# A change to a kernel

A Trainium2 kernel in raw Bass. Each change is traced through the code before it is run; then its result is given, and at the end why.

## The inputs

From the reference program:

~~~python
D_MODEL = 2048
BATCH = 1
SEQ = 128
DEPTH = 1
DEC_BATCH = 1
DEC_SEQ = 512
PAST_LEN = 128
GRID_W = 64
N_MOD = 6
EPS = 1e-6
DN_HEADS = 8
DN_DK = 128
DN_DV = 128
DN_CHUNK = 64
CONV_K = 3
QK_W = DN_HEADS * DN_DK
V_W = DN_HEADS * DN_DV
GM_GROUPS = 8
GM_CH = 128
GM_WIDTH = GM_GROUPS * GM_CH
GM_CHUNK = 128
N_IN = 2 * QK_W + 2 * V_W + 4 * DN_HEADS + 2 * GM_WIDTH + 2 * D_MODEL
PEER_HEADS = 8
PEER_NKEYS = 128
PEER_EXPERTS = PEER_NKEYS * PEER_NKEYS
PEER_DKEY = 256
PEER_TOPK = 16
PEER_TOKEN_BLOCK = 128
kernel_name = "hybrid_deltanet_gmlp_peer_diffusion_step"
_drawn_inputs = setup_inputs
def setup_inputs(seed: int = 0) -> dict:
    key = jax.random.key(seed)
    ks = jax.random.split(key, 32)
    f32 = jnp.float32
    L, D = DEPTH, D_MODEL
    nrm = lambda k, shape, scale: jax.random.normal(k, shape, f32) * scale
    dt = jnp.exp(jax.random.uniform(ks[11], (L, 2, DN_HEADS), f32, np.log(1e-3), np.log(1e-1)))
    return {
        'x_prompt': nrm(ks[0], (BATCH, SEQ, D), 1.0),
        'x_sample': nrm(ks[1], (DEC_BATCH, DEC_SEQ, D), 1.0),
        'state_delta': nrm(ks[2], (DEC_BATCH, DEPTH, 2, DN_HEADS, DN_DK, DN_DV), DN_DK ** -0.5),
        'c': nrm(ks[3], (DEC_BATCH, D), 1.0),
        'c_ctx': nrm(ks[4], (D,), 1.0),
        'w_mod': nrm(ks[5], (L, D, N_MOD * D), D ** -0.5),
        'b_mod': nrm(ks[6], (L, N_MOD * D), 0.02),
        'norm_mix': 1.0 + nrm(ks[7], (L, D), 0.02),
        'w_in': nrm(ks[8], (L, D, N_IN), D ** -0.5),
        'conv_w': nrm(ks[9], (L, CONV_K, 2 * QK_W + V_W), CONV_K ** -0.5),
        'dn_a_log': jnp.log(jax.random.uniform(ks[10], (L, 2, DN_HEADS), f32, 1.0, 16.0)),
        'dn_dt_bias': dt + jnp.log(-jnp.expm1(-dt)),
        'dn_norm': 1.0 + nrm(ks[12], (L, DN_DV), 0.02),
        'gm_norm': 1.0 + nrm(ks[13], (L, GM_WIDTH), 0.02),
        'gm_w_s': nrm(ks[14], (L, GM_GROUPS, GM_CHUNK, GM_CHUNK), GM_CHUNK ** -0.5),
        'gm_b_s': 1.0 + nrm(ks[15], (L, GM_GROUPS, GM_CHUNK), 0.02),
        'w_branch_a': nrm(ks[16], (L, V_W, D), V_W ** -0.5),
        'w_branch_b': nrm(ks[17], (L, GM_WIDTH, D), GM_WIDTH ** -0.5),
        'w_out': nrm(ks[18], (L, D, D), D ** -0.5),
        'norm_ffn': 1.0 + nrm(ks[19], (L, D), 0.02),
        'peer_w_query': nrm(ks[20], (L, D, PEER_HEADS, PEER_DKEY), D ** -0.5),
        'peer_sub_keys': nrm(ks[21], (L, PEER_HEADS, 2, PEER_NKEYS, PEER_DKEY // 2), (PEER_DKEY // 2) ** -0.5),
        'peer_u': nrm(ks[22], (L, PEER_EXPERTS, D), D ** -0.5),
        'peer_v': nrm(ks[23], (L, PEER_EXPERTS, D), PEER_HEADS ** -0.5),
        'norm_final': 1.0 + nrm(ks[24], (D,), 0.02),
    }
def setup_inputs(seed=0):
    import zlib
    import numpy as np
    out = dict(_drawn_inputs(seed))
    spreads = {}
    factors = {'dn_norm': 22.505,
     'gm_norm': 20.016,
     'gm_b_s': 22.832,
     'norm_ffn': 10.89,
     'norm_final': 8.146}
    for name, (base, spread) in spreads.items():
        noise = np.random.default_rng([zlib.crc32(name.encode()), seed]).standard_normal(out[name].shape)
        drawn = base * np.exp(spread * noise) if base else spread * noise
        out[name] = __import__('jax').numpy.asarray(drawn.astype(out[name].dtype))
    for name, factor in factors.items():
        out[name] = (out[name] * factor).astype(out[name].dtype)
    return out
~~~

## The kernel

This version passes the check below. Parts that the changes do not touch are left out, as marked.

~~~python
import math
from contextlib import ExitStack
import numpy as np
import concourse.bass as bass
from concourse import mybir
from concourse.alu_op_type import AluOpType as ALU
ACT = mybir.ActivationFunctionType
AX_X = mybir.AxisListType.X
F32 = mybir.dt.float32
I32 = mybir.dt.int32
U32 = mybir.dt.uint32
P = 128
# ... lines 13 to 23 left out
COL = 512
# ... lines 25 to 32 left out
M_FIRST = 2 * D // COL
# ... lines 34 to 195 left out
def mod_tile(pe, t, m):
    n, kq = m // 4, m % 4
    pe.wait_ge(t.mod_full[m % 3], 16 * (m // 3 + 1))
    if kq == 0:
        after(pe, t.mod_copied, n)
    modulate(pe, t.ps[:, 6, :], t, 4 * kq, t.mod_slot[m % 3], kq == 0, kq == 3).then_inc(t.mod_used, 1)
# ... lines 202 to 287 left out
                                       op0=ALU.mult, op1=ALU.add).then_inc(t.rows_used, 1)
    else:
        nc.vector.tensor_scalar(total, rows, seg.weight[:, p:p + 1], None, ALU.mult).then_inc(t.rows_used, 1)
def use_rows(dve, nc, t, rows):
    for e in rows:
        slot, full, landed = t.place[e]
        dve.wait_ge(full, landed)
        if turns(t, e):
            weigh(dve, nc, t, e)
        use_row(dve, nc, t, e, slot)
def gelu_rows(act, nc, t, rows):
    for e in rows:
        if turns(t, e):
            seg, _, _ = of_row(t, e)
            act.wait_ge(t.rows_used, e)
            nc.scalar.activation(seg.dots, seg.dots, ACT.Gelu_apprx_tanh).then_inc(t.gelu_done, 1)
def modulation(nc, t, a):
    groups = M_FIRST
    tiles = 4 * groups
    x = [t.m[:, DD:DD + D]] + [t.m[:, C + i * D:C + (i + 1) * D] for i in range(NB - 1)]
    normed = x[0:1] + [t.m[:, o:o + D] for o in (DD + D, DD + 2 * D, DD + 3 * D, E + D)]
    c, l = t.group[:2]
    turns_at = {24: range(0, 2), 25: range(2, 4), 26: range(4, 6), 27: range(6, 8), 28: range(8, 11), 29: range(11, 14),
                30: range(14, 16)}
    lat_kept, ctx_kept, input_turned = (t.sem("mo_" + n) for n in ("lat_kept", "ctx_kept", "input_turned"))
    row_enc = t.m[0:2, BG:BG + (NB - 1) * D // 2].rearrange("p (b n) -> p b n", b=NB - 1)
    which = t.m[0:2, BG + 4096:BG + 4096 + P]
    col_enc = t.m[:, BG + 5120:BG + 5120 + D // 2]
    part = [t.m[:, E + i * COL:E + (i + 1) * COL] for i in range(2)]
    bias = t.m[:, E + 1024:E + 1024 + 2 * KD]
    cond_in, pos_in, small_done, sel_step = (t.sem("mo_" + n) for n in ("cond_in", "pos_in", "small_done", "sel_step"))
    copied, turned, row_ps, row_read, rows_in = (t.sem("mo_" + n) for n in (
        "copied", "turned", "row_ps", "row_read", "rows_in"))
    x_done, sumsq, rstd, xn_done, biased = (t.sem("mo_" + n) for n in ("x_done", "sumsq", "rstd", "xn_done", "biased"))
    ss, root, inv = t.stat[:, 48:53], t.stat[:, 53:58], t.stat[:, 58:63]
    with nc.Block() as block:
        @block.sync
        def _(sp):
            sp.dma_start(t.cond[:], a["cond"]).then_inc(cond_in, 16)
            sp.dma_start(t.ident[:], a["c_ident"]).then_inc(cond_in, 16)
            for n in range(tiles):
                load_tile(sp, t, a["w_mod"], n, n)
            for n in range(4):
                load_tile(sp, t, a["w_qkv"], tiles + n, n)
        @block.scalar
        def _(act):
            act.wait_ge(cond_in, 32)
            act.wait_ge(small_done, 1)
            nc.scalar.activation(t.scond[:, :, 0:2], t.cond[:], ACT.Silu).then_inc(small_done, 1)
            act.dma_start(row_enc, a["c_row_enc"]).then_inc(pos_in, 16)
            act.dma_start(which, a["c_which"]).then_inc(pos_in, 16)
            act.dma_start(col_enc, a["c_col_enc"]).then_inc(pos_in, 16)
            for b in range(NB):
                act.dma_start(x[b], a["x"][b]).then_inc(rows_in, 16)
            act.dma_start(t.tri[:], a["c_tri"]).then_inc(t.x_in, 16)
            act.dma_start(t.small[:, 1:33], a["c_small"]).then_inc(t.x_in, 16)
            act.dma_start(t.small[:, 33:34], a["dn_norm"]).then_inc(t.x_in, 16)
            act.dma_start(t.cw[:], a["conv_w"]).then_inc(t.x_in, 16)
            act.dma_start(t.gate_const[:, 0:16], a["a_log"].partition_broadcast(P)).then_inc(t.x_in, 16)
            act.dma_start(t.gate_const[:, 16:32], a["dt_bias"].partition_broadcast(P)).then_inc(t.x_in, 16)
            act.dma_start(t.stat[:, 32:48], a["norm_mix"]).then_inc(t.x_in, 16)
            act.dma_start(bias, a["b_mod_t"]).then_inc(t.x_in, 16)
            def copy(n):
                tile_done(act, t, 4 * n + 3)
                after(act, turned, n - 1)
                nc.scalar.activation(part[n % 2], t.ps[:, n % 2, :], ACT.Copy).then_inc(copied, 1)
            for b in range(NB):
                copy(b)
                if b:
                    act.wait_ge(row_read, 2 * b)
                    act.wait_ge(x_done, b)
                else:
                    act.wait_ge(rows_in, 16 * NB)
                nc.scalar.activation(t.ps[:, 4:8, :].rearrange("p a n -> p (a n)"), x[b],
                                     ACT.Square, accum_out=ss[:, b:b + 1]).then_inc(sumsq, 1)
                act.wait_ge(sumsq, b + 1)
            act.wait_ge(rstd, 1)
            nc.scalar.activation(root, root, ACT.Sqrt).then_inc(rstd, 1)
            for n in range(NB, groups):
                copy(n)
# ... lines 368 to 374 stand in the diff
            nc.scalar.activation(t.gate_const[:, 0:16], t.gate_const[:, 0:16], ACT.Exp).then_inc(t.init, 1)
        @block.tensor
        def _(pe):
            def turn(n):
                pe.wait_ge(copied, n + 1)
                for j in range(4):
                    o = 2 * (4 * n + j)
                    mm = pe.matmul(t.ps[:, 2, o:o + 2], part[n % 2][:, j * P:(j + 1) * P], t.sel[:, 0:2],
                                   start=True, stop=True)
                mm.then_inc(turned, 1)
            def encode(i):
                if i == 0:
                    pe.wait_ge(pos_in, 48)
                else:
                    pe.wait_ge(row_read, i)
                pe.matmul(t.ps[:, 3, :], which, row_enc[:, i // 2, i % 2 * COL:(i % 2 + 1) * COL],
                          start=True, stop=True).then_inc(row_ps, 1)
            def turn_input(k):
                pe.wait_ge(xn_done, NB)
                after(pe, lat_kept, k - 1)
                after(pe, ctx_kept, k - 1)
                for b in range(NB):
                    out = t.ps[:, 4 + k % 2, (b - 1) * P:b * P] if b else t.ps[:, 6 + k % 2, 0:P]
                    mm = pe.transpose(out, normed[b][:, k * P:(k + 1) * P], t.ident[:])
                mm.then_inc(input_turned, 1)
            pe.wait_ge(small_done, 2)
            pe.wait_ge(sel_step, 3)
            for n in range(groups):
                after(pe, copied, n - 1)
                for kq in range(4):
                    tile_full(pe, t, 4 * n + kq)
                    mm = modulate(pe, t.ps[:, n % 2, :], t, 4 * kq, tile_slot(t, 4 * n + kq), kq == 0, kq == 3)
                    mm.then_inc(t.tile_done, 1)
                    if 13 <= 4 * n + kq < 21:
# ... lines 409 to 415 stand in the diff
        def _(dve):
            nc.vector.memset(t.scond[:], 0.0).then_inc(small_done, 1)
            nc.vector.memset(t.ones[:], 1.0).then_inc(t.init, 1)
            nc.vector.memset(t.eps, EPS).then_inc(t.init, 1)
            nc.vector.memset(t.q_log, -0.5 * math.log(P)).then_inc(t.init, 1)
            dve.wait_ge(cond_in, 32)
            nc.vector.tensor_tensor(t.sel[:], t.ident[:, 0:32], t.ident[:, 32:64], ALU.add).then_inc(sel_step, 1)
            for j in (2, 3):
                dve.wait_ge(sel_step, j - 1)
                nc.vector.tensor_tensor(t.sel[:], t.sel[:], t.ident[:, 32 * j:32 * j + 32], ALU.add).then_inc(sel_step, 1)
            dve.wait_ge(rows_in, 16 * NB)
            dve.wait_ge(pos_in, 48)
            for b in range(1, NB):
                for i in range(2):
                    dve.wait_ge(row_ps, 2 * b + i - 1)
                    cols = x[b][:, i * COL:(i + 1) * COL]
                    nc.vector.tensor_tensor(cols, t.ps[:, 3, :], cols, ALU.add).then_inc(row_read, 1)
                nc.vector.tensor_tensor(x[b][:, D // 2:D], x[b][:, D // 2:D], col_enc, ALU.add).then_inc(x_done, 1)
            dve.wait_ge(sumsq, NB)
            nc.vector.tensor_scalar(root, ss, 1.0 / D, EPS, ALU.mult, ALU.add).then_inc(rstd, 1)
            dve.wait_ge(rstd, 2)
            nc.vector.reciprocal(inv, root).then_inc(rstd, 1)
            dve.wait_ge(rstd, 3)
            for b in range(NB):
                nc.vector.tensor_scalar(normed[b], x[b], inv[:, b:b + 1], None, ALU.mult).then_inc(xn_done, 1)
            for k in range(KD):
                dve.wait_ge(input_turned, k + 1)
                nc.vector.tensor_copy(c.h[:, k, :], t.ps[:, 6 + k % 2, 0:P]).then_inc(ctx_kept, 1)
            dve.wait_ge(turned, groups)
            dve.wait_ge(t.x_in, 16 * 8)
            for i, out in ((0, t.shift1), (1, t.scale1)):
                nc.vector.tensor_tensor(out[:], t.ps[:, 2, 2 * KD * i:2 * KD * (i + 1)].rearrange("p (k c) -> p k c", c=2),
                                        wide(bias[:, KD * i:KD * (i + 1)], 2), ALU.add).then_inc(biased, 1)
            dve.wait_ge(biased, 2)
            nc.vector.scalar_tensor_tensor(out=t.scale1[:], in0=t.scale1[:], scalar=1.0, in1=wide(t.stat[:, 32:48], 2),
                                           op0=ALU.add, op1=ALU.mult).then_inc(t.init, 1)
        @block.gpsimd
        def _(pool):
            pool.wait_ge(row_read, 2 * (NB - 1))
            pool.wait_ge(x_done, NB - 1)
            pool.wait_ge(t.tile_done, tiles - 3)
            for m in range(3):
                mod_load(pool, t, a, m)
    t.tiles += tiles
def qkv(nc, t, a, g, block):
    nt, nb, ctx = g.nt, g.nb, g.ctx
    h, heads = g.h, g.heads
    y = [g.d(i * nt, nt) for i in range(2)]
    s = [g.d((2 + i) * nt, nt) for i in range(2)]
    sq, norm = g.d(4 * nt, nt), g.d(5 * nt, nt)
    wg = g.d(6 * nt, KD * 32).rearrange("p (k n) -> p k n", k=KD)
    gate_part = g.d(6 * nt + KD * 32, nt)
    blocks = slice(g.first, g.first + nb)
    beta, log_decay, beg, gl = (x[:, blocks, :] for x in (t.beta, t.log_decay, t.beg, t.g))
    consts_in, conv_step, psum_read, silu_done, sq_done, norm_ps, norm_step, qk_done, gates_ps, gates = (
        t.sem("qk_" + n) for n in ("consts_in", "conv_step", "psum_read", "silu_done", "sq_done", "norm_ps", "norm_step",
                                   "qk_done", "gates_ps", "gates"))
    first_staged, scaled = t.sem("qk_first_staged"), t.sem("qk_scaled")
    tiles, normed = 3 * H, 2 * H
    behind = take(t, [0] * tiles if ctx else [2] + [4, 5] * 10 + [4, 2, 0], 6)
    q, sums, raws = (18, 5, 4) if ctx else (4, 6, 7)
    raw = t.ps[:, raws, 0:32 * nb].rearrange("p (b n) -> p b n", b=nb)
    @block.sync
    def _(sp):
        sp.dma_start(wg.rearrange("p k n -> p (k n)"), a["w_gates"]).then_inc(consts_in, 16)
        sp.dma_start(g.d(4096, 2304), a["c_masks"]).then_inc(consts_in, 16)
        for n in range(4, tiles):
            load_tile(sp, t, a["w_qkv"], n, n)
        sp.wait_ge(consts_in, 32)
    @block.gpsimd
    def _(pool):
        for n in range(tiles):
            if ctx:
                mod_feed(pool, t, a, n)
            else:
                if 1 <= n <= normed:
                    pool.wait_ge(norm_step, 2 * n)
                    nc.gpsimd.tensor_tensor(heads[:, n - 1, :], s[(n - 1) % 2], norm, ALU.mult).then_inc(qk_done, 1)
                if n == 0:
                    pool.wait_ge(t.index_done, 2)
                gather_rows(pool, nc, t, a, behind, n)
# ... lines 497 to 1008 left out
def branches(nc, t, a, g, block):
# ... lines 1010 to 1065 left out
    def _(pe):
        def turn(n):
            after(pe, oT_read, n - 1)
            pe.wait_ge(o_staged, n + 1)
            for b in range(nb):
                mm = pe.transpose(t.ps[:, 4 + n % 2, b * P:(b + 1) * P], staged[n % 2][:, b], t.ident[:])
            mm.then_inc(oT_ps, 1)
# ... lines 1073 to 1084 left out
        for n in range(H):
# ... lines 1086 to 1090 left out
            turn(n)
            if ctx:
                spare(m0 + n)
        for c in range(2):
            for kq in range(4):
                tile_full(pe, t, H + 4 * c + kq)
                for b in range(nb):
                    if kq == 0 and c == 0:
                        pe.wait_ge(z_read, H)
                    if kq == 0 and c == 1:
                        pe.wait_ge(oT_read, H)
                    for kk in range(4):
                        k = 4 * kq + kk
                        mm = pe.matmul(t.ps[:, 4 * c + b, :], h[:, k, b * P:(b + 1) * P],
                                       tile_slot(t, H + 4 * c + kq)[:, kk * COL:(kk + 1) * COL],
                                       start=(k == 0), stop=(k == KD - 1))
                    if kq == 3 and b < nb - 1:
# ... lines 1108 to 1307 left out
def merge_one(nc, t, a, g, block):
# ... lines 1309 to 1319 left out
    def _(sp):
        n = 0
        for c in range(4):
            for name, tiles in weights:
                for kq in range(tiles):
                    if n >= 4:
                        load_tile(sp, t, a[name], n, tiles * c + kq)
# ... lines 1327 to 1340 left out
    def _(pe):
        def turn(c):
            pe.wait_ge(sum_done, c + 1)
            after(pe, merged_done, c - 1)
            for k in range(4):
                mm = pe.transpose(t.ps[:, 4 + c % 2, k * P:(k + 1) * P], row_part[:, k * P:(k + 1) * P], t.ident[:])
            mm.then_inc(turned, 1)
# ... lines 1348 to 1350 left out
        for c in range(4):
            for s, (x, tiles) in enumerate(((h, 4), (g.on, 2), (h, 4), (g.gm, 2))):
# ... lines 1353 to 1355 left out
                for kq in range(tiles):
                    tile_full(pe, t, n)
                    for kk in range(4):
                        k = 4 * kq + kk
# ... lines 1360 to 1363 left out
                if c and s == 0:
                    turn(c - 1)
# ... lines 1366 to 1370 left out
        turn(3)
# ... lines 1372 to 1425 left out
def output_projection(nc, t, a, g, block):
# ... lines 1427 to 1521 left out
    def _(pe):
        if last:
            pe.wait_ge(t.part_step, KD)
        def part_products(c, kq, b):
            if kq == 0 and c >= 2:
                pe.wait_ge(part_done, nb * (c - 2) + b + 1)
            for kk in range(4):
                k = 4 * kq + kk
                mm = pe.matmul(t.ps[:, 4 * (c % 2) + b, :], merged[:, k, b * P:(b + 1) * P],
                               tile_slot(t, 4 * c + kq)[:, kk * COL:(kk + 1) * COL],
# ... lines 1532 to 1534 left out
            elif kq == 3:
                mm.then_inc(bank_done, 1)
        for c in range(3 if last else 4):
            for kq in range(4):
                tile_full(pe, t, 4 * c + kq)
                if ctx and c == 0 and kq >= 2:
                    pe.wait_ge(t.merged_done, kq + 1)
                for b in range(nb):
                    part_products(c, kq, b)
        if last:
            for b in range(nb):
                for kq in range(4):
                    if b == 0:
                        tile_full(pe, t, 12 + kq)
                    part_products(3, kq, b)
# ... lines 1550 to 1900 left out
def experts(nc, t, a, block):
# ... lines 1902 to 1931 left out
    slot_of, fill, before, last_in, fills = [], [], [], [None] * 4, [0] * 4
# ... lines 1933 to 1995 left out
    def _(pe):
# ... lines 1997 to 2025 left out
        def turn(q):
            pe.wait_ge(folded, max(8, 4 * q + 4))
            after(pe, joined, 2 * (q - 1))
            for i, (low, n) in enumerate(((0, P), (P, P - SPARE))):
                for c in range(4 * q, 4 * q + 4):
                    mm = pe.transpose(t.ps[0:n, turn_banks[q % 2][i], c % 4 * P:(c % 4 + 1) * P],
                                      kept[:, c, low:low + n], t.ident[:])
            mm.then_inc(turned, 1)
# ... lines 2034 to 2047 left out
        def add_rows(h):
            n = 2 * HALF * h + HALF
            for first, w in passes[h]:
# ... lines 2051 to 2057 left out
                for s in range(HALF):
# ... lines 2059 to 2071 left out
                    if h and first == 8 and s in (16, 32):
                        turn(s // 16 - 1)
                    if h and first == 12 and s == 40:
                        turn(2)
# ... lines 2076 to 2091 left out
        turn(3)
# ... lines 2093 to 2370 left out
def row_tiles(w):
    n, kq = w.shape[1] // COL, w.shape[0] // (4 * P)
    return np.ascontiguousarray(w.reshape(kq, 4, P, n, COL).transpose(3, 0, 2, 1, 4)).reshape(kq * n, P, TILE)
# ... lines 2374 to 2446 left out
~~~

## The check

Each version is built for the chip and then run in the instruction-level simulator with its race detector on. The run must end, and the outputs must be finite and agree with the reference within bounds. A version can fail by a data race, a semaphore race, a deadlock, NaN or inf, wrong values, a read of memory that it has not written, or a refusal by the build. The simulator fills memory that was never written with NaN and refuses most reads of bytes that still belong to an earlier tile.

## Change 1, to the kernel above

~~~diff
--- before.py
+++ after.py
@@ -368,7 +368,7 @@
                 for k in range(8 * (n - NB), min(8 * (n - NB) + 8, KD)):
                     act.wait_ge(input_turned, k + 1)
                     nc.scalar.activation(l.h[:, k, :], t.ps[:, 4 + k % 2, :], ACT.Copy).then_inc(lat_kept, 1)
-                if n == groups - 2:
+                if n == groups - 1:
                     for b in range(1, NB):
                         act.dma_start(t.x_rows[b], x[b]).then_inc(t.x_spilled, 16)
             act.wait_ge(t.x_in, 16 * 8)
@@ -409,7 +409,9 @@
                         encode(4 * n + kq - 13)
                     for k in turns_at.get(4 * n + kq, ()):
                         turn_input(k)
-                if n:
+                    if n == groups - 1 and kq == 1:
+                        turn(n - 1)
+                if 0 < n < groups - 1:
                     turn(n - 1)
             turn(groups - 1)
         @block.vector
~~~

### Trace

1. Hunks, in order.
 - Hunk 1, scalar queue: the spill of `x[b]`, b = 1..NB-1, into `t.x_rows[b]` (`t.x_spilled`, +16 each) moves from n == groups-2 to n == groups-1.
 - Hunk 2, tensor queue: inside the kq loop, `turn(n - 1)` is issued at n == groups-1, kq == 1. It reads `part[(n-1) % 2]` and `t.sel`, writes PSUM bank 2, waits on `copied` and increments `turned`.
 - Hunk 2, second part: the trailing call is now guarded by `0 < n < groups - 1`. `turn(groups - 1)` stays.

2. Numbers. D = 2048 and COL = 512 give groups = M_FIRST = 8 and tiles = 32. `x` is one slice plus NB-1, and `normed` has 1 + 4 entries, so NB = 5. The pairs in `turns_at` run to k = 15, so KD = 16.

3. Is every turn still issued once and in order? n = 0: none. n = 1..6: turn(0)..turn(5) after kq = 3. n = 7: turn(6) after tile 29. Then turn(7). That is 8 increments in the same order from one engine, so `turned` values keep their meaning. ACT's `after(act, turned, n - 1)` for copy(7) asks for 6, meaning turn(5). DVE's `dve.wait_ge(turned, groups)` still gets 8.

4. Can turn(6) read `part[0]` too early? It begins with `pe.wait_ge(copied, n + 1)`, so copied >= 7, i.e. copy(6) finished. copy(7) writes `part[1]` and no copy(8) exists, so nothing overwrites `part[0]` beneath it within this block.

5. Could that wait at tile 29 close a cycle? On ACT:
 - n = 5 does copy(5), then keeps k = 0..7, which PE turns at tiles 24..27.
 - copy(6) needs tile 27 done and turned >= 5, which is turn(4), issued at the end of n = 5.
 - Then ACT keeps k = 8..15.
 On PE, the end of n = 6 issues turn(5), which wants copied >= 6, from copy(5). At tile 28, turn_input(10) waits lat_kept >= 9, and lat_kept 9 is k = 8, kept after copy(6) in ACT's stream. PE has therefore already depended on copy(6) before tile 29. The new wait adds nothing that lies ahead of PE.

6. The rest of n = 7: tile 29 does turn_input(11..13) and then turn(6). Tile 30 does turn_input(14, 15), needing lat_kept 13 and 14 and ctx_kept likewise, produced by ACT and DVE from input_turned already issued. Tile 31 finishes. ACT reaches copy(7) after k = 15, with tile 31 done; turn(7) follows. No cycle appears. The bodies of `after` and `tile_done` are left out, but their use is unchanged.

7. PSUM: bank 1 holds the open group of n = 7, between kq = 1 and kq = 2, when turn(6) runs. Does its start=True harm it? Per the Trainium skill's PSUM page, a first_mm clears bits only in the bank it writes. turn(6) writes bank 2, columns 48..55, each as a single start/stop product, so bank 1 keeps its bits. Columns 0..47 in bank 2 lose bits, not data, and nothing accumulates there. The only printed reader of bank 2 is DVE after turned >= 8, so there is no cross-engine overlap on that bank either.

8. Operands of turn(6) are the same slices as before. `t.sel` is covered by `pe.wait_ge(sel_step, 3)` before the loop. The parameter n of `turn` is local, and its `mm` too; `mm.then_inc(t.tile_done, 1)` has already been attached.

9. Spill, sources: does x[1..4] hold final values, and does it stay intact? ACT waited `act.wait_ge(x_done, b)` for b up to 4 in the square loop, so the DVE writes are seen. Between the old place and the new one ACT runs only copy(7), writing `part[1]`. In the old text that copy followed the DMA issue without a completion wait, and copy(5) already wrote the same bytes before it. `normed[1..4]` are separate slices, written before input_turned 16.

10. Could Pool's `mod_load` overwrite x before the later spill? Its waits are row_read 8, x_done 4 and tile_done 29. None involves x_spilled, before or after the change, and the old spill came only after input_turned 16 at tile 30. An overlap would have been unordered in the passing version too, and the printed waits name the encoding buffers' consumers. The slot addresses are left out.

11. Later consumers: no printed wait inside this block reads `x_spilled`, so no cycle arises. Its total stays 64. The spill is known finished through its semaphore, and the old spill could also be outstanding at block end; the waits in later phases are in omitted lines.

12. Weighing: the riskiest access is turn(6)'s earlier read of `part[0]` amid bank 1's open group, closed by `pe.wait_ge(copied, n + 1)` and by the separate bank 2. The later spill leaves a small residual doubt in hidden lines. The forecast is a pass.

Verdict before the run: it passes the check (chance of passing: 93 in 100).

### Result

The version passed the check. It also gave the right result on a Trainium2 chip.

## Why change 1 passed

A near version deadlocked:

~~~text
DeadlockException: Deadlock detected!
simulate(): machine quiescent with 52 timeline(s) still parked — deadlock:
  core 0 I-151: parked on SemWait { wait: SyncWait { sync_type: semaphore, id: 143, ant_name: Some("mo_row_read"), wait_mode: sem_ge_imm, wait_value: Some(2), wait_reg: None }, receive_overhead_ns: 4 }
  core 0 I-313: parked on SemWait { wait: SyncWait { sync_type: semaphore, id: 140, ant_name: Some("mo_copied"), wait_mode: sem_ge_imm, wait_value: Some(3), wait_reg: None }, receive_overhead_ns: 29 }
[cut]
~~~

From that version to this one:

~~~diff
--- before.py
+++ after.py
@@ -410,6 +410,8 @@
                     for k in turns_at.get(4 * n + kq, ()):
                         turn_input(k)
-                    if n and kq == 1:
+                    if n == groups - 1 and kq == 1:
                         turn(n - 1)
+                if 0 < n < groups - 1:
+                    turn(n - 1)
             turn(groups - 1)
         @block.vector
~~~

The risk is an earlier `turn` stalling the in-order tensor queue before work that ACT needs. The near version ran `turn(n - 1)` at kq == 1 for every n >= 1. At n = 3, tile 13, PE issues `encode(0)`, then `turn(2)` waits for copied >= 3. `copy(2)` sits in ACT's stream behind b = 1's `act.wait_ge(row_read, 2 * b)`, i.e. 2. The second row_read needs `encode(1)`, which PE issues only at tile 14. The message shows these values: I-151 parked on mo_row_read 2 (likely ACT) and I-313 on mo_copied 3 (likely PE).

Here the guard `if 0 < n < groups - 1:` keeps turn(2) after tile 15, behind encodes 0, 1 and 2. Only `if n == groups - 1 and kq == 1:` moves a turn. At tile 29 all eight encodes, issued at tiles 13 to 20, are past. turn(6) needs copied >= 7. copy(6) needs tile 27 and turned 5, both already issued, and ACT's keeps of k = 0..7 before it are fed by tiles 24 to 27. PE's own turn_input(10) at tile 28, with lat_kept >= 9, already lies beyond copy(6).

The deciding rule comes from the code: a wait must not precede, on its own queue, an instruction its signal depends on.

The trace in hindsight. The forecast was right. Step 5 decided it: lat_kept >= 9 at tile 28 already implies copy(6), so the wait at tile 29 adds no dependency. Steps 3, 4 and 7 close the turn order, the reuse of `part[0]` and bank 2. Steps 6, 10 and 11 touched left-out lines: the bodies of `after` and `tile_done`, the slot addresses, and the later waits on `x_spilled`. The simulator pass, with its race detector, settles the doubt over the later spill for that check, and the chip run gave the right result. The trace did not examine why the early turn is confined to the last group, where the encodes of tiles 13 to 20 are over.

To carry over. When a waiting instruction moves earlier in an in-order queue, follow its semaphore back through the producer's stream, and check for each loop trip that nothing the producer needs is issued later on the moved instruction's own queue.
